# A change to a kernel

A Trainium2 kernel in raw Bass. Each change is traced through the code before it is run; then its result is given, and at the end why.

## The inputs

From the reference program:

~~~python
D_MODEL = 1024
BATCH = 1
SEQ = 2048
DEPTH = 2
DEC_BATCH = 8
DEC_SEQ = 1
PAST_LEN = 4096
PAGE_SIZE = 128
HEAD_DIM = 64
GROUP_W = D_MODEL // 4
CONV_W = GROUP_W
CONV_K = 3
RWKV_W = GROUP_W
RWKV_HEADS = RWKV_W // HEAD_DIM
LORA_W = 64
LORA_A = 64
RWKV_SHIFT_W = 3 * RWKV_W + LORA_W + LORA_A
MLA_HEADS = GROUP_W // HEAD_DIM
Q_RANK = 256
KV_RANK = 128
NOPE_DIM = 64
ROPE_DIM = 32
V_DIM = HEAD_DIM
MLA_W = MLA_HEADS * V_DIM
N_MEM = 256
MEM_HEADS = 4
MEM_W = MEM_HEADS * HEAD_DIM
D_MIX = CONV_W + RWKV_W + MLA_W + MEM_W
IN_SPLITS = (CONV_W, CONV_W, CONV_W, CONV_W, RWKV_SHIFT_W, RWKV_W, Q_RANK, KV_RANK, ROPE_DIM, MLA_W, MEM_W, MEM_W)
D_IN = 4 * CONV_W + RWKV_SHIFT_W + RWKV_W + Q_RANK + KV_RANK + ROPE_DIM + MLA_W + 2 * MEM_W
RWKV_SPLITS = (RWKV_W, RWKV_W, RWKV_W, LORA_W, LORA_A)
Q_BLOCK = 128
RMS_EPS = 1e-6
LNX_EPS = 64e-5
ROPE_BASE = 10000.0
DECAY_SCALE = 0.6065306597
MLA_SCALE = (NOPE_DIM + ROPE_DIM) ** -0.5
NEG_INF = -1e30
~~~

The reference program's inputs, by name, type and shape:

~~~text
x_prompt: float32 [1, 2048, 1024]
x_sample: float32 [8, 1, 1024]
cache_ckv: float32 [2, 320, 128, 128]
cache_krope: float32 [2, 320, 128, 32]
cache_mem_k: float32 [2, 8, 256, 4, 64]
cache_mem_v: float32 [2, 8, 256, 4, 64]
state_conv: float32 [2, 8, 2, 256]
state_rwkv_shift: float32 [2, 8, 896]
state_rwkv: float32 [2, 8, 4, 64, 64]
page_table: int32 [8, 32]
mem_prompt: float32 [1, 256, 1024]
pre_norm_g: float32 [2, 1024]
post_norm_g: float32 [2, 1024]
w_in: float32 [2, 1024, 3360]
w_out: float32 [2, 1024, 1024]
conv_w: float32 [2, 3, 256]
rwkv_mu: float32 [2, 896]
rwkv_w0: float32 [2, 256]
rwkv_w2: float32 [2, 64, 256]
rwkv_a0: float32 [2, 256]
rwkv_a2: float32 [2, 64, 256]
rwkv_k_k: float32 [2, 256]
rwkv_k_a: float32 [2, 256]
rwkv_r_k: float32 [2, 4, 64]
rwkv_lnx_g: float32 [2, 256]
rwkv_lnx_b: float32 [2, 256]
mla_q_norm_g: float32 [2, 256]
mla_w_uq: float32 [2, 256, 384]
mla_kv_norm_g: float32 [2, 128]
mla_w_uk: float32 [2, 128, 4, 64]
mla_w_uv: float32 [2, 128, 4, 64]
mem_norm_g: float32 [2, 1024]
w_mem_k: float32 [2, 1024, 256]
w_mem_v: float32 [2, 1024, 256]
~~~

## The kernel

This version passes the check below. Parts that the changes do not touch are left out, as marked.

~~~python
from contextlib import ExitStack
import concourse.bass as bass
import numpy as np
from concourse import mybir
F32 = mybir.dt.float32
BF16 = mybir.dt.bfloat16
I32 = mybir.dt.int32
ALU = mybir.AluOpType
ACT = mybir.ActivationFunctionType
AX = mybir.AxisListType.X
MULT, ADD, SUB, POW, MAX, MIN = ALU.mult, ALU.add, ALU.subtract, ALU.pow, ALU.max, ALU.min
P = 128
D = 1024
KD = D // P
L = 2
S = 2048
NS = 8
T = 256
NB = S // T
# ... lines 20 to 22 left out
NH = 4
PAST, PAGE, NPHYS = 4096, 128, 320
NPG = PAST // PAGE
R, RD, NOPE = 128, 32, 64
# ... lines 27 to 34 left out
GROUPS = [("wlal", 1792, 128), ("k", 1280, 256), ("r", 1024, 256), ("v", 1536, 256), ("ckv", 2432, 192),
          ("qd", 2176, 256), ("mq", 2848, 256), ("cx", 512, 256), ("cc", 256, 256), ("cb", 0, 256),
          ("cg", 768, 256), ("rg", 1920, 256), ("ag", 2592, 256), ("mg", 3104, 256)]
NG = len(GROUPS)
TILES = [(g, i, 128 * i, min(128, w - 128 * i)) for g, (_, _, w) in enumerate(GROUPS) for i in range((w + 127) // 128)]
NTILES = len(TILES)
BY_ACT = {"wlal", "k", "r", "v", "ckv", "qd", "mq", "cx"}
ACT_TILES = [t for t, x in enumerate(TILES) if GROUPS[x[0]][0] in BY_ACT]
LAST = [max(t for t, x in enumerate(TILES) if x[0] == g) for g in range(NG)]
DVE_TILES = [t for t, x in enumerate(TILES) if GROUPS[x[0]][0] not in BY_ACT]
OUT_ORDER = [0, 1, 4, 5, 6, 7, 2, 3]
PAIRS = [t for t, x in enumerate(TILES) if t < 17 and x[1] == 0 and GROUPS[x[0]][2] == 256]
NPAIR = len(PAIRS)
# ... lines 48 to 66 left out
def loads_of_slot(g):
    return 16 * sum(2 if GROUPS[q][1] == 0 else 1 for q in range(g % 2, g + 1, 2))
# ... lines 69 to 96 left out
class Block:
    def __init__(self, l, block, m=None, e=None):
        self.m, self.e = m, e
        self.l, self.block, self.prompt = l, block, block is not None
        self.px = l * IT + block + 1 if self.prompt else l * IT
        self.ot = l * IT + (block if self.prompt else NB)
        if self.prompt:
            self.it, self.ip, self.tok, self.n, self.tiles = l * NB + block, l * NB + block, block * T, T, 2
        else:
            self.n, self.tiles = NS, 1
        self.ns = NS if block == 0 else 0
        self.unit = l * NS + block - 1 if block else None
        self.steps = 0
        self.turns = self.prompt and block + 1 < NB
        self.last = self.prompt and block + 1 == NB
        self.bank = 0 if self.last else 4
        self.fast = bool(block)
        self.fp = l * (NB - 1) + block - 1 if self.fast else None
class Sig:
    def __init__(self, ctx, nc, name, n, base=0):
        self.h, self.n, self.base = ctx.enter_context(nc.semaphore(name)), n, base
    def at(self, it, k):
        return it * self.n + (k + self.base)
def build_program(nc, a):
    ctx = ExitStack()
    with ctx:
        def sb(name, shape, dt=F32):
            return ctx.enter_context(nc.sbuf_tensor(name, shape, dt))
        begun = []
        def sig(name, n, base=0):
            s = Sig(ctx, nc, name, n, base)
            if base:
                begun.append(s)
# ... lines 130 to 138 stand in the diff
        pr = sb("pr", [P, 7, T + 1])
        halo = sb("halo", [P, 7])
# ... lines 141 to 156 left out
        postg = sb("postg", [P, D])
        cs = sb("cs", [NOPE + RD, 2, T])
        xin = sb("xin", [P, 2, D])
# ... lines 160 to 185 left out
        PP = [ctx.enter_context(nc.psum_tensor(f"bank{i}", [P, 512], F32)) for i in range(8)]
        tsum = wout[:, :, :].rearrange("p a (b k t) -> p (a b) k t", b=2, k=KD // 2)
# ... lines 188 to 214 left out
        PTe = [[whole(t) for t in (T1, T2, T3, eP)],
               [pr[:, 2 * i:2 * i + 2, 1:1 + T].rearrange("p a (b q) -> p a b q", b=2) for i in range(3)] + [whole(Ls)]]
# ... lines 217 to 219 left out
        shn = Q96f[0:NS, 0:896]
        cvn = qr[0:2 * NS, 0, :]
# ... lines 222 to 228 stand in the diff
        pieces = [Gf[:, 0:1024], Gf[:, 1024:2048], KRf, Sm[:, :, :].rearrange("p a k -> p (a k)")]
        krg = OO[:, :, :].rearrange("p a t -> p (a t)")
# ... lines 231 to 238 left out
        woutq = [wout[:, 0, :], wout[:, 1, :], flat4(PT), flat4(XX)]
        woutd = [wout[:, 0, :], wout[:, 1, :]] + [winf[:, i * D:(i + 1) * D] for i in range(4)] \
            + [kv[:, 6144 + i * D:6144 + (i + 1) * D] for i in range(2)]
# ... lines 242 to 245 left out
        def small(o, k, rows=slice(0, P)):
            return kv[rows, 7680 + o:7680 + o + k * NS].rearrange("p (k b) -> p k b", b=NS)
# ... lines 248 to 257 left out
        def K(name, n=None, m=P):
            w = dict(CONSTS)[name] if n is None else n
# ... lines 260 to 265 left out
        mgram = K("mgram").rearrange("p (a q) -> p a q", a=3)
        mlev = K("mlev").rearrange("p (a q) -> p a q", a=6)
# ... lines 268 to 274 stand in the diff
        s_mw = sig("memory_weights_loaded", 32)
        s_vt = sig("vectors_transposed", 1)
# ... lines 277 to 279 left out
        s_mem = {n: sig("mem_" + n, c, int(n == "out")) for n, c in dict(ss=2, xn=2, tp=2, hT=1, kv=2, kvr=1, kt=1, out=64, pw=2, pr=2).items()}
# ... lines 281 to 294 left out
        s_wi = [sig(f"w_in_loaded{i}", loads_of_slot(NG - 2 + i)) for i in range(2)]
        s_pj = sig("projected", NTILES, base=1)
        s_pa = sig("projection_read", NTILES)
# ... lines 298 to 304 stand in the diff
        s_sac = sig("sample_scalar_steps_done", max(SAC.values()))
        s_spo = sig("sample_roots_done", 3)
        s_sbk = sig("sample_banks_read", 5)
        s_scs = sig("sample_rope_loaded", 48)
# ... lines 309 to 317 stand in the diff
        s_sqd = sig("squares_summed", 3)
        s_bor = sig("bonus_read", 1)
# ... lines 320 to 324 left out
        s_kc = sig("rotary_columns_copied", 1)
# ... lines 326 to 374 left out
        s_wou = sig("w_out_used", KD, base=1)
# ... lines 376 to 401 left out
        s_dxe = sig("decode_exponentials", 1)
# ... lines 403 to 409 stand in the diff
        def sample_rows(l):
            return xres[l, S:S + NS, :] if l else a["x_sample"][:, 0, :]
        blk = ctx.enter_context(nc.Block())
        def prompt_loop(eng, body, l):
            for m in range(NB // 2):
                for e in range(2):
                    body(Block(l, m * 2 + e, m, e), m, e)
# ... lines 417 to 435 left out
        def _(sp):
            for s in begun:
                sp.sem_inc(s.h, 1)
            sp.dma_start(cst[:, :], a["cst"]).then_inc(s_const.h, 16)
            sp.dma_start(fmask[:, :], a["fm"]).then_inc(s_const.h, 16)
            sp.wait_ge(s_const.h, 32)
            def memory_loads(l):
                sl = bass.ds(l, 1)
                sp.wait_ge(s_pj.h, s_pj.at(l * NB, 0))
                sp.dma_start(memx, a["mem_prompt"][0].rearrange("(t p) d -> p t d", p=P)).then_inc(s_mtl.h, 16)
                def rows(name, src):
                    n = dict(VECS)[name]
                    sp.dma_start(vecrow[VOFF[name]:VOFF[name] + n, :], src.rearrange("a (n p) -> (a n) p", p=P)).then_inc(s_lvl.h, 16)
                sp.wait_ge(s_vr.h, s_vr.at(l, 0))
                rows("pre", a["pre_norm_g"][sl, :])
                rows("conv", a["conv_w"][sl].rearrange("a k c -> a (k c)"))
                rows("mu", a["rwkv_mu"][sl, :])
                rows("w0", a["rwkv_w0"][sl, :])
                rows("a0", a["rwkv_a0"][sl, :])
                rows("kk", a["rwkv_k_k"][sl, :])
                rows("ka", a["rwkv_k_a"][sl, :])
                rows("rk", a["rwkv_r_k"][sl].rearrange("a h d -> a (h d)"))
                rows("lg", a["rwkv_lnx_g"][sl, :])
                rows("lb", a["rwkv_lnx_b"][sl, :])
                rows("qn", a["mla_q_norm_g"][sl, :])
                rows("kn", a["mla_kv_norm_g"][sl, :])
                rows("mn", a["mem_norm_g"][sl, :])
                wm = kv[:, 0:4096].rearrange("p (k n) -> p k n", k=KD)
# ... lines 464 to 469 left out
            for l in range(L):
                sl = bass.ds(l, 1)
                count = [0]
                def put(dst, src):
                    sp.dma_start(dst, src).then_inc(s_lw.h, 16)
# ... lines 475 to 478 left out
                def load_x(px, tok):
                    sp.wait_ge(s_xn.h, s_xn.at(px, 0))
                    if px == l * IT + 2:
                        sp.sem_inc(s_x.h, 16)
# ... lines 483 to 489 stand in the diff
                for p in (0, RD, NOPE):
                    sp.dma_start(scs[p:p + RD, :, :], csd[:, :, S:S + NS].rearrange("c p t -> p c t")).then_inc(s_scs.h, 16)
                put(postg[:, :], a["post_norm_g"][sl, :].broadcast_to([P, D]))
# ... lines 493 to 502 left out
                def block(B):
                    rope_rows(B)
                    for g in range(2 if B.block else 0, NG):
# ... lines 506 to 517 stand in the diff
                    for p in (0, NOPE):
                        sp.dma_start(cs[p:p + RD, :, 0:n], csd[:, :, bass.ds(tok, n)].rearrange("c p t -> p c t")).then_inc(s_cs.h, 16)
                def store_rows(ot, tok):
                    sp.wait_ge(s_of.h, s_of.at(ot, 1))
                    o = xres[l + 1:l + 2, bass.ds(tok, T), :].rearrange("a (t p) d -> p (a t) d", p=P)
                    sp.dma_start(o, xin[:, :, :]).then_inc(s_od.h, 16)
                def memory_rows(u, it):
                    sp.wait_ge(s_lvr.h, s_lvr.at(it, 1))
                    b = u % NS
                    sp.dma_start(dmk[:, :, :], a["cache_mem_k"][sl, b].rearrange("a (t p) h d -> p (a t) (h d)", p=P)).then_inc(s_dml.h, 16)
# ... lines 528 to 533 stand in the diff
                        sp.wait_ge(s_pj.h, s_pj.at(ip, LAST[g - 2] + 1))
# ... lines 535 to 541 stand in the diff
                        sp.wait_ge(s_wou.h, s_wou.at(it, 0))
                    elif i < 4 and last:
                        sp.wait_ge(s_pj.h, s_pj.at(ip, 25))
# ... lines 545 to 552 left out
                def prompt_block(B, m, e):
                    block(B)
                    if B.block + 1 < NB:
# ... lines 556 to 558 left out
                    if B.block + 1 < NB:
# ... lines 560 to 562 left out
                    if B.turns:
# ... lines 564 to 566 left out
                    sp.dma_start(xin[:, :, :], prompt_rows(l, B.tok)).then_inc(s_xl.h, 16)
                    for i in range(6, KD):
# ... lines 569 to 595 left out
                B = Block(l, None)
                if l + 1 < L:
# ... lines 598 to 606 left out
                sp.dma_start(xin[0:NS, 0, :], sample_rows(l)).then_inc(s_xl.h, 16)
            sp.wait_ge(s_od.h, L * IT * s_od.n + 1)
            sp.wait_ge(s_state.h, L * s_state.n + 1)
            sp.wait_ge(s_sts.h, L * s_sts.n)
            sp.wait_ge(s_co.h, L * NB * s_co.n + 1)
            sp.wait_ge(s_sco.h, L * s_sco.n)
            sp.wait_ge(s_mem["out"].h, L * s_mem["out"].n + 1)
        @blk.tensor
        def _(pe):
            def mm(out, lhsT, rhs, start=True, stop=True):
                return pe.matmul(out, lhsT, rhs, start=start, stop=stop, skip_group_check=True)
# ... lines 618 to 622 left out
            def turn_memory(l):
                for j in range(2):
                    pe.wait_ge(s_mem["xn"].h, s_mem["xn"].at(l, j + 1))
                    for dt in range(KD):
# ... lines 627 to 629 left out
            def turn_x(px, j, k=1, bank=6):
# ... lines 631 to 633 left out
                for dt in range(KD):
# ... lines 635 to 638 left out
            def tile(B, t, k0=0, k1=KD):
                g, i, c, f = TILES[t]
                bank = tile_bank(t)
                if k0 == 0:
                    if i == 0:
                        pe.wait_ge(s_wi[g % 2].h, s_wi[g % 2].at(B.ip, loads_of_slot(g)))
                    if f == 64:
                        pe.wait_ge(s_kc.h, s_kc.at(B.ip, 1))
                    if B.fast and t in (7, 8):
                        pe.wait_ge(s_pp.h, s_pp.at(B.fp, 2))
                    elif B.fast and t in (17, 18):
                        pe.wait_ge(s_pp.h, s_pp.at(B.fp, NPAIR))
# ... lines 651 to 661 left out
                        pe.wait_ge(s_pa.h, s_pa.at(B.ip, t - 1))
                if f == 64:
# ... lines 664 to 688 stand in the diff
                elif i in (2, 3, 5):
                    pe.wait_ge(s_pp.h, s_pp.at(B.fp, {2: 1, 3: 3, 5: 4}[i]))
                elif i == 4:
# ... lines 692 to 711 stand in the diff
                    pe.wait_ge(s_sbk.h, s_sbk.at(B.l, B.block))
                if B.fast:
# ... lines 714 to 737 left out
            def rest(B, n):
# ... lines 739 to 773 left out
                    else:
                        tile(B, 19 + (s - 34) // 8, (s - 34) % 8, (s - 34) % 8 + 1)
# ... lines 776 to 782 stand in the diff
                                  pr[r0:r0 + 64, 6, 1:1 + B.n])
                last.then_inc(s_lo.h, 1)
# ... lines 785 to 794 left out
            def rwkv_chunks(B):
                ip = B.ip
                if B.fast:
                    pe.wait_ge(s_pp.h, s_pp.at(B.fp, 6))
# ... lines 799 to 802 left out
                def natural(j):
# ... lines 804 to 806 left out
                    for p in range(2):
                        for i, src in enumerate((pr[:, 4 + p, 1 + j * P:1 + (j + 1) * P], Kt[:, p, j * P:(j + 1) * P],
                                                 Bp[:, p, j * P:(j + 1) * P])):
                            tr(PP[4 + p][:, i * P:(i + 1) * P], src, P)
# ... lines 811 to 822 left out
                def grams(j):
                    for p in range(2):
                        for col, src in ((0, Bp), (P, Kt)):
                            for c in range(2):
                                for h in range(2):
                                    last = mm(PP[2 * j + h][half(c), p * T + col:p * T + col + P], src[half(h), p, tok(j, c)],
# ... lines 829 to 1222 left out
            pe.wait_ge(s_const.h, 32)
            for l in range(L):
# ... lines 1225 to 1228 left out
                pe.wait_ge(s_mem["hT"].h, s_mem["hT"].at(l, 1))
# ... lines 1230 to 1282 left out
        def _(v):
# ... lines 1284 to 1294 left out
            def normalise_memory(l):
                for j in range(2):
                    v.wait_ge(s_mem["ss"].h, s_mem["ss"].at(l, j + 1))
                    last = v.tensor_scalar(st[:, 4 + j:5 + j], st[:, j:j + 1], 1.0 / D, EPS, MULT, ADD)
                    inverse_roots(s_mem["pw"], s_mem["pr"], last, l, j + 1)
# ... lines 1300 to 1302 left out
            def take_memory(l):
# ... lines 1304 to 1306 left out
                last.then_inc(s_mem["hT"].h, 1)
            def seen_tiles(B, k):
                v.wait_ge(s_pa.h, s_pa.at(B.ip, k))
            def token_sums(B):
                h = [[hT[:, a * 4:(a + 1) * 4, j * P:(j + 1) * P] for j in range(2)] for a in range(2)]
                v.wait_ge(s_hT.h, s_hT.at(B.px + 1, 2))
                v.wait_ge(s_wou.h, s_wou.at(B.ot, 6))
                v.tensor_tensor(tsum[:, 0], h[0][1], h[0][0], SUB)
                v.tensor_tensor(tsum[:, 2], h[1][1], h[0][1], SUB)
                drain()
                v.tensor_tensor(tsum[:, 1], h[1][1], tsum[:, 0], SUB)
                drain()
                v.tensor_tensor(tsum[:, 3], h[1][0], tsum[:, 1], SUB).then_inc(s_tc.h, 1)
            def take_pair(B, i, dst):
                t = PAIRS[i]
                X, Y = (PP[tile_bank(t + a)][:, :].rearrange("p (q t) -> p q t", q=4) for a in range(2))
                v.wait_ge(s_p1.h, s_p1.at(B.fp, i + 1))
                v.tensor_tensor(dst[:, 0, :].rearrange("p (a t) -> p a t", a=2), X[:, 1:3, :],
                                first[i % 2].unsqueeze(1).broadcast_to([P, 2, P]), ADD)
                drain()
                v.wait_ge(s_pj.h, s_pj.at(B.ip, t + 2))
                v.tensor_tensor(partial, Y[:, 0:2, :], dst[:, 0, P:T].unsqueeze(1).broadcast_to([P, 2, P]), ADD)
                drain()
                v.tensor_tensor(dst[:, 0, P:T], Y[:, 2, :], partial[:, 0, :], ADD)
                v.tensor_tensor(dst[:, 1, 0:P], Y[:, 3, :], partial[:, 1, :], ADD)
                v.tensor_tensor(dst[:, 1, P:T], Y[:, 0, :], partial[:, 1, :], ADD).then_inc(s_pp.h, 1)
                drain()
            def shift(B, a0, a1, seen):
                n = B.n
                if B.fast and a1 - a0 == 2:
                    take_pair(B, seen // 2 - 1, pr[:, a0:a1, 1:1 + n])
                else:
                    seen_tiles(B, seen)
                cur = pr[:, a0:a1, 1:1 + n]
                d = T3[:, 0:a1 - a0, 0:n]
                v.tensor_copy(halo[:, a0:a1], pr[:, a0:a1, n:n + 1].rearrange("p a o -> p (a o)"))
                v.tensor_tensor(d, pr[:, a0:a1, 0:n], cur, SUB)
# ... lines 1344 to 1347 left out
                v.tensor_copy(pr[:, a0:a1, 0:1], halo[:, a0:a1].unsqueeze(2)).then_inc(s_shift.h, 1)
                drain()
            def rwkv_prepare(B):
                it, n = B.it, B.n
                kx, rx, vx = (pr[:, i:i + 2, 1:1 + n] for i in (2, 0, 4))
# ... lines 1353 to 1362 left out
                    decode_memory_scores(B.unit)
                shift(B, 4, 6, 7)
# ... lines 1365 to 1371 stand in the diff
                for p in range(2):
                    v.tensor_tensor_scan(Ls[:, p, :], K("scan"), sw[:, p, :], 0.0, MULT, ADD)
                drain()
                v.tensor_tensor(T3[:, :, :], Ls[:, :, :], sw[:, :, :], SUB).then_inc(s_sg.h, 1)
                if B.fast:
# ... lines 1377 to 1393 left out
                if B.fast:
# ... lines 1395 to 1416 left out
                if B.fast:
# ... lines 1418 to 1426 left out
            def bonus(B):
                n = B.n
                v.wait_ge(s_sqd.h, s_sqd.at(B.it, 3))
                v.tensor_tensor(bon[:, :, 0:n], halves(3, n), pr[:, 4:6, 1:1 + n], MULT).then_inc(s_bor.h, 1)
# ... lines 1431 to 1437 left out
            def convolution_input(B):
                if not B.fast:
# ... lines 1440 to 1474 left out
            def rwkv_chunks(B):
# ... lines 1476 to 1480 left out
                for j in range(2):
# ... lines 1482 to 1496 left out
                    for c in range(2):
                        Q, X = slice(64 * c, 64 * c + 64), slice(64 - 64 * c, 128 - 64 * c)
# ... lines 1499 to 1501 left out
                    v.tensor_tensor(xi, K("id64").unsqueeze(1).broadcast_to([P, 2 * NH, 64]), xi, SUB).then_inc(s_grr.h, 1)
# ... lines 1503 to 1506 left out
                for lev in range(5):
# ... lines 1508 to 1514 left out
                    for j in range(2):
# ... lines 1516 to 1521 left out
                        v.tensor_tensor(XI[j][:, 0, 2:4, :], XI[j][:, 0, 2:4, :], d, SUB).then_inc(s_xxr.h, 1)
                    drain()
                for j in range(2):
                    for c in range(2):
                        Q = slice(64 * c, 64 * c + 64)
# ... lines 1527 to 1648 left out
            def sample_latents(B):
# ... lines 1650 to 1679 left out
                src = PP[1][:, 0:32].rearrange("p (h b) -> p b h", h=NH)
# ... lines 1681 to 1746 left out
            def sample_states(l, steps):
# ... lines 1748 to 1750 left out
                for i in steps:
                    spread(l, i)
                    v.wait_ge(s_spe.h, s_spe.at(l, SPE["spread"] + i))
                    for q in range(2):
                        rows = PP[q][:, :].rearrange("p (a j) -> p a j", j=64)
# ... lines 1756 to 1821 left out
            def decode_shift(n):
# ... lines 1823 to 1830 left out
                v.tensor_tensor(sd[:, 40:48].rearrange("p (t h) -> p t h", t=2), sd[:, 64:72].rearrange("p (t h) -> p t h", t=2),
                                PP[7][:, 404:408].unsqueeze(1).broadcast_to([P, 2, NH]), SUB).then_inc(s_dm2.h, 1)
# ... lines 1833 to 1846 left out
            def sample_memory(l):
                v.reciprocal(msum[:, :, :, :].rearrange("p b a h -> p (b a h)"), msum[:, :, :, :].rearrange("p b a h -> p (b a h)"))
                drain()
                for h in range(2):
                    H = slice(64 * h, 64 * h + 64)
# ... lines 1852 to 1865 left out
            v.wait_ge(s_const.h, 32)
# ... lines 1867 to 1946 left out
        def _(act):
            ctx.enter_context(nc.allow_non_contiguous_dma(reason="rows of small states"))
            act.wait_ge(s_const.h, 32)
            for l in range(L):
                sl, sn = bass.ds(l, 1), bass.ds(l + 1, 1)
                def memory_squares(l):
                    act.wait_ge(s_mtl.h, s_mtl.at(l, 16))
                    for j in range(2):
                        act.activation(junk[:, j * D:(j + 1) * D], memx[:, j, :], ACT.Square, accum_out=st[:, j:j + 1]).then_inc(s_mem["ss"].h, 1)
# ... lines 1956 to 1965 left out
                def sum_squares(px, tiles=2, out=flat3(OO)):
# ... lines 1967 to 1970 left out
                    for j in range(tiles):
                        if j:
                            act.drain()
                        act.activation(out[:, 0:D], rows_of(px)[:, j, :], ACT.Square, accum_out=st[:, j:j + 1]).then_inc(s_ss.h, 2 // tiles)
# ... lines 1975 to 1980 left out
                def take_h(px, j, cols, k=1, bank=6):
                    act.wait_ge(s_xt.h, s_xt.at(px, j + k))
                    w = cols.stop - cols.start
                    for dt in range(KD):
                        last = act.mul(hT[:, dt, cols], PP[bank + dt // 4][:, (dt % 4) * P:(dt % 4) * P + w], V("pre", dt))
# ... lines 1986 to 1988 left out
                def take_tile(B, t, o):
                    f = TILES[t][3]
                    bank = tile_bank(t)
                    act.wait_ge(s_pj.h, s_pj.at(B.ip, t + 1))
                    if f == 64:
                        if B.ns:
# ... lines 1995 to 2001 left out
                    if B.ns:
                        act.activation(sproj[0:f, t, :], PP[bank][0:f, T:T + NS], ACT.Copy)
                    tiles = {7: 7, 17: 9}.get(t, 1) if B.fast else 1
                    act.activation(o, PP[bank][0:o.shape[0], 0:T], ACT.Copy).then_inc(s_pa.h, tiles)
                def copy_first(B, i):
                    act.wait_ge(s_px.h, s_px.at(B.fp, i + 1))
                    if i >= 2:
                        act.wait_ge(s_pp.h, s_pp.at(B.fp, i - 1))
                    act.activation(first[i % 2], PP[tile_bank(PAIRS[i])][:, 0:P], ACT.Copy).then_inc(s_p1.h, 1)
                def begin(B):
                    it, n, w = B.it, B.n, min(B.n, P)
                    dst = {"wlal": pr[:, 6:7], "k": pr[:, 2:4], "r": pr[:, 0:2], "v": pr[:, 4:6], "qd": qd,
                           "mq": mq, "cx": cxs}
                    def take(name):
                        for t, (g, i, c, f) in enumerate(TILES):
                            if GROUPS[g][0] != name:
                                continue
                            if B.fast and t in PAIRS:
                                copy_first(B, PAIRS.index(t))
# ... lines 2021 to 2032 left out
                    def halves(bank, m, parts=P):
# ... lines 2034 to 2040 stand in the diff
                    take("k")
# ... lines 2042 to 2047 left out
                    for p in range(2):
                        act.activation(sw[:, p, 0:n], halves(4, n)[:, p, :], ACT.Tanh, bias=nvec[:, p:p + 1], scale=0.5)
                        last = act.activation(aa[:, p, 0:n], halves(5, n)[:, p, :], ACT.Tanh, bias=nvec[:, 2 + p:3 + p], scale=0.5)
                    last.then_inc(s_lor.h, 1)
# ... lines 2052 to 2106 left out
                def finish(B):
                    it, w = B.ot, min(B.n, P)
                    act.wait_ge(s_wou.h, s_wou.at(it, KD))
# ... lines 2110 to 2114 left out
                    if not B.prompt:
                        act.wait_ge(s_of.h, s_of.at(it, 1))
                        act.dma_start(xres[sn, S:S + NS, :].rearrange("a p d -> p (a d)"), xin[0:NS, 0, :]).then_inc(s_od.h, 16)
# ... lines 2118 to 2122 left out
                def block(B, m, e):
# ... lines 2124 to 2134 left out
                    def queries(i):
                        act.wait_ge(s_qp.h, s_qp.at(B.it, i + 1))
                        H = slice(2 * i, 2 * i + 2)
# ... lines 2138 to 2140 left out
                        act.activation(Q96[NOPE:NOPE + RD, H, :], x[NOPE + RD:P], ACT.Copy).then_inc(s_qpr.h, 1)
# ... lines 2142 to 2153 left out
                    def gate(x, g):
                        act.drain()
                        act.activation(g[:, :, :], x, ACT.Tanh, scale=0.5).then_inc(s_ge.h, 1)
# ... lines 2157 to 2176 left out
                    for out, src in ((a["ckv"], ckvN), (a["krope"], kro[:, :, :])):
                        act.dma_start(out[sl, bass.ds(B.tok, T), :].rearrange("a (t p) c -> p (a t) c", p=P), src).then_inc(s_co.h, 16)
# ... lines 2179 to 2252 left out
                    if B.turns:
# ... lines 2254 to 2271 left out
                def sample_gates():
                    act.wait_ge(s_sdv.h, s_sdv.at(l, SDV["shifted"]))
                    act.activation(sge, sproj[:, 19:27, :], ACT.Tanh, scale=0.5)
                    act.activation(spr[0:64, 6, :], spr[0:64, 6, :], ACT.Tanh).then_inc(s_sac.h, 1)
                    act.wait_ge(s_spe.h, s_spe.at(l, SPE["lora"]))
                    for p in range(2):
                        c = slice(p * NS, (p + 1) * NS)
                        act.activation(ssw[:, p, :], PP[0][:, c], ACT.Tanh, bias=nvec[:, p:p + 1], scale=0.5)
                        last = act.activation(saa[:, p, :], PP[1][:, c], ACT.Tanh, bias=nvec[:, 2 + p:3 + p], scale=0.5)
# ... lines 2281 to 2284 left out
                act.mul(nvec[:, 0:2], V("w0", 0, 2), 0.5)
                act.mul(nvec[:, 2:4], V("a0", 0, 2), 0.5)
# ... lines 2287 to 2293 stand in the diff
                sum_squares(px + 1, 2, junk)
                act.wait_ge(s_xt.h, s_xt.at(px, 2))
# ... lines 2296 to 2304 left out
                if l + 1 < L:
                    memory_squares(l + 1)
                finish(Block(l, None))
        @blk.gpsimd
        def _(pool):
# ... lines 2310 to 2312 left out
            pool.wait_ge(s_const.h, 32)
# ... lines 2314 to 2327 left out
            def x_roots(px, tiles=2):
                k = 2 // tiles
                for j in range(tiles):
# ... lines 2331 to 2333 left out
                    pool.tensor_scalar(st[:, 4 + j:5 + j], st[:, 4 + j:5 + j], 1.0 / D, EPS, MULT, ADD)
# ... lines 2335 to 2340 left out
            for l in range(L):
                def memory_roots(l):
                    for j in range(2):
                        root(s_mem["pw"], s_mem["pr"], l, j + 1, st[:, 4 + j:5 + j])
# ... lines 2345 to 2354 left out
                def gather(b, q):
                    dst, cache, g = (pieces[q], "cache_ckv", 16) if q < 4 else (krg, "cache_krope", 4)
# ... lines 2357 to 2384 stand in the diff
                        x_roots(B.px + 1)
                    pool.wait_ge(s_y.h, s_y.at(B.ip, 4))
                    for q in range(3):
                        gather(B.block, q)
# ... lines 2389 to 2396 stand in the diff
                        pool.tensor_tensor(sinv, sinv, mhalf[:, :].unsqueeze(2).broadcast_to([P, 2, NS]), POW).then_inc(s_spo.h, 1)
                    out_roots(B)
                prompt_loop(lambda: pool, block, l)
                if l + 1 < L:
                    memory_roots(l + 1)
                out_roots(Block(l, None))
    return nc
_OUTS = [("xres", (L + 1, S + T, D)), ("ckv", (L, S + NS, R)), ("krope", (L, S + NS, RD)),
         ("mem_k", (L, NM, 256)), ("mem_v", (L, NM, 256)), ("conv_p", (L, 2, 256)), ("conv_s", (L, NS, 2, 256)),
         ("shift_p", (L, 896)), ("shift_s", (L, NS, 896)), ("st_p", (L, NH, HD, HD)), ("st_s", (L, NS, NH, HD, HD))]
def kernel(**inputs):
# ... lines 2408 to 2413 left out
    arrays["cs"] = rope_tables()
    q, c = np.arange(P)[:, None], np.arange(P)[None, :]
    arrays["fm"] = np.where(c <= q, 0.0, NEG).astype(ml_dtypes.bfloat16)
    args = {k: nc.dram_tensor(f"in_{k}", x.shape, mybir.dt.from_np(x.dtype), kind="ExternalInput").ap()
# ... lines 2418 to 2423 stand in the diff
    return (g["xres"][L, :S][None], g["xres"][L, S:S + NS][:, None],
            g["ckv"][:, :S][:, None], g["ckv"][:, S:][:, :, None],
            g["krope"][:, :S][:, None], g["krope"][:, S:][:, :, None],
            g["mem_k"].reshape(L, 1, NM, NH, HD), g["mem_v"].reshape(L, 1, NM, NH, HD),
            g["conv_p"][:, None], g["conv_s"], g["shift_p"][:, None], g["shift_s"],
            g["st_p"][:, None], g["st_s"])
~~~

## The check

Each version is built for the chip and then run in the instruction-level simulator with its race detector on. The run must end, and the outputs must be finite and agree with the reference within bounds. A version can fail by a data race, a semaphore race, a deadlock, NaN or inf, wrong values, a read of memory that it has not written, or a refusal by the build. The simulator fills memory that was never written with NaN and refuses most reads of bytes that still belong to an earlier tile.

## Change 1, to the kernel above

~~~diff
--- before.py
+++ after.py
@@ -130,9 +130,8 @@
             return s
         cst = sb("cst", [P, NCONST])
         fmask = sb("fmask", [P, P], BF16)
-        win = sb("win", [P, 2, KD, 256])
+        win = sb("win", [P, 2, 7 * KD // 2 * P])
         wout = sb("wout", [P, 2, D])
-        wsum = sb("wsum", [P, 2, 3, KD // 2, P])
         hT = sb("hT", [P, KD, T + NS])
         sproj = sb("sproj", [P, NTILES, NS])
         mix = sb("mix", [P, 8, T])
@@ -222,7 +221,9 @@
         memx = hT[:, :, :].rearrange("p k t -> p (k t)")[:, 0:2 * D].rearrange("p (j d) -> p j d", j=2)
         xfirst = kv[:, 4096:6144].rearrange("p (j d) -> p j d", j=2)
         memT = kv[:, 8192:10240].rearrange("p (k n) -> p k n", k=KD)
-        winf = win[:, :, :, :].rearrange("p s k n -> p (s k n)")
+        winf = win[:, :, :].rearrange("p s n -> p (s n)")
+        win2 = [win[:, s, 0:KD * 256].rearrange("p (k n) -> p k n", k=KD) for s in range(2)]
+        win7 = [win[:, s, :].rearrange("p (m k n) -> p m k n", m=7, k=KD // 2) for s in range(2)]
         Gf = G[:, :, :, :].rearrange("p h a t -> p (h a t)")
         KRf = KR[:, :, :, :, :].rearrange("p a j k t -> p (a j k t)")
         XXf = XX[:, :, :, :].rearrange("p h a t -> p (h a t)")
@@ -268,7 +269,6 @@
         def bc(ap, shape):
             return ap.broadcast_to(shape)
         s_const = sig("const_loaded", 0)
-        s_xfill = sig("row_tile_filled", 0)
         s_lvl = sig("layer_vectors_loaded", 16 * len(VECS))
         s_lw = sig("layer_weights_loaded", 16 * 9)
         s_mtl = sig("memory_tokens_loaded", 16)
@@ -298,7 +298,9 @@
         s_px = sig("pair_first_bank_done", NPAIR)
         s_p1 = sig("pair_first_product_copied", NPAIR)
         s_pp = sig("pair_read", NPAIR)
-        s_ws = sig("weight_sums_ready", 4 * NPAIR)
+        s_ws = sig("weight_sums_ready", NPAIR)
+        s_wst = [sig(f"weight_sums_stored{i}", 0) for i in range(2)]
+        s_wy = [sig(f"pair_second_weights_loaded{i}", 16 * sum(p[0] % 2 == i for p in map(TILES.__getitem__, PAIRS))) for i in range(2)]
         s_tc = sig("token_sums_ready", 1)
         s_spe = sig("sample_products_done", max(SPE.values()))
         s_sdv = sig("sample_vector_steps_done", max(SDV.values()))
@@ -309,9 +311,8 @@
         s_sco = sig("sample_latents_written", 32)
         s_cv = sig("convolution_input_ready", 1)
         s_shift = sig("token_shift_done", 4)
-        s_th = sig("tanh_ready", 1)
         s_lo = sig("lora_done", 1)
-        s_lor = sig("lora_read", 1)
+        s_lor = sig("lora_scalar_steps_done", 2)
         s_sg = sig("decay_summed", 1)
         s_dec = sig("decay_factors_ready", 1)
         s_sq = sig("squares_ready", 3)
@@ -403,7 +404,15 @@
         s_dv = sig("decode_values_done", 1)
         s_dvc = sig("decode_values_copied", 1)
         s_dvt = sig("decode_values_joined", 1)
-        xres, csd = a["xres"], a["cs"]
+        xres, csd, wfast = a["xres"], a["cs"], a["wfast"]
+        def pair_of(g):
+            return PAIRS.index(LAST[g] - 1) if LAST[g] - 1 in PAIRS else None
+        def turn_of_slot(i):
+            return sum(TILES[PAIRS[q]][0] % 2 == TILES[PAIRS[i]][0] % 2 for q in range(i + 1))
+        STORED = [32 * sum(TILES[t][0] % 2 == s for t in PAIRS) for s in range(2)]
+        REPACKED = 16 * NPAIR
+        def stored(l, s, n):
+            return l * (STORED[s] + REPACKED) + n
         def prompt_rows(l, tok):
             rows = xres[l, tok:tok + T, :] if l else a["x_prompt"][0, tok:tok + T, :]
             return rows.rearrange("(t p) d -> p t d", p=P)
@@ -483,7 +492,7 @@
                     sp.dma_start(xin[:, :, :], prompt_rows(l, tok)).then_inc(s_x.h, 16)
                 sp.wait_ge(s_xn.h, s_xn.at(l * IT, 0))
                 if l == 0:
-                    sp.dma_start(xin[NS:P, 0, :], a["x_prompt"][0, 0:P - NS, :]).then_inc(s_xfill.h, 16)
+                    sp.dma_start(xin[NS:P, 0, :], a["x_prompt"][0, 0:P - NS, :]).then_inc(s_const.h, 16)
                     sp.dma_start(xin[0:NS, 0, :], sample_rows(l)).then_inc(s_x.h, 16)
                 else:
                     sp.sem_inc(s_x.h, 16)
@@ -506,12 +515,31 @@
                         if g == 3 and B.block:
                             store_rows(B.ot - 1, B.tok - T)
                         if g == 11:
+                            if not B.block:
+                                for s in range(2):
+                                    sp.wait_ge(s_wst[s].h, stored(l, s, STORED[s]))
                             out_weights(B.ot, B.ip, 0)
                             out_weights(B.ot, B.ip, 1)
                         if g == 6 and B.turns:
                             sp.wait_ge(s_od.h, s_od.at(B.ot, 0))
                             load_x(B.px + 1, B.tok + T)
+                        if not B.block and g >= 2 and pair_of(g - 2) is not None:
+                            store_sums(pair_of(g - 2))
                         in_weights(B.ip, g)
+                        if not B.block and g in (9, 10, 11):
+                            for i in {9: (0, 1), 10: (2, 3, 4), 11: (5, 6)}[g]:
+                                repack(i)
+                def store_sums(i):
+                    s = TILES[PAIRS[i]][0] % 2
+                    sp.wait_ge(s_ws.h, s_ws.at(l, i + 1))
+                    sp.dma_start(wfast[l, i, :, 4 * 512:7 * 512], win[:, s, 4 * 512:7 * 512]).then_inc(s_wst[s].h, 16)
+                    sp.dma_start(wfast[l, i, :, 2 * 512:3 * 512], wout[:, s, 0:512]).then_inc(s_wst[s].h, 16)
+                def repack(i):
+                    c = GROUPS[TILES[PAIRS[i]][0]][1]
+                    rows = a["w_in"][l, :, c:c + P].rearrange("(k p) n -> p k n", p=P)
+                    sp.dma_start(wfast[l, i, :, 0:2 * 512].rearrange("p (k n) -> p k n", n=P), rows).then_inc(s_wst[0].h, 16)
+                    rows = a["w_in"][l, D // 2:D, c + P:c + 2 * P].rearrange("(k p) n -> p k n", p=P)
+                    sp.dma_start(wfast[l, i, :, 3 * 512:4 * 512].rearrange("p (k n) -> p k n", n=P), rows).then_inc(s_wst[1].h, 16)
                 def rope_rows(B):
                     tok, n = B.tok, B.n
                     sp.wait_ge(s_kvd.h, s_kvd.at(B.it, 0))
@@ -528,6 +556,10 @@
                     sp.dma_start(dmv[:, :, :], a["cache_mem_v"][sl, b].rearrange("a (t p) h d -> p (a t) (h d)", p=P)).then_inc(s_dml.h, 16)
                 def in_weights(ip, g):
                     _, c0, w = GROUPS[g]
+                    i = pair_of(g)
+                    if ip % NB and i is not None:
+                        pair_weights(ip, g, i)
+                        return
                     if g < 2:
                         sp.wait_ge(s_pj.h, s_pj.at(ip - 1, LAST[NG - 2 + g] + 1) if ip % NB else s_pj.at(ip, 0))
                     else:
@@ -535,7 +567,23 @@
                     w = 160 if GROUPS[g][0] == "ckv" else w
                     src = a["w_in"][sl, :, c0:c0 + w].rearrange("a (k p) n -> p (a k) n", p=P)
                     for k0, k1 in ([(0, KD)] if c0 else [(1, KD), (0, 1)]):
-                        sp.dma_start(win[:, g % 2, k0:k1, 0:w], src[:, k0:k1, :]).then_inc(s_wi[g % 2].h, 16)
+                        sp.dma_start(win2[g % 2][:, k0:k1, 0:w], src[:, k0:k1, :]).then_inc(s_wi[g % 2].h, 16)
+                def pair_weights(ip, g, i):
+                    s, fp = g % 2, l * (NB - 1) + ip % NB - 1
+                    before = pair_of(g - 2) if g >= 2 else None
+                    if i == 0:
+                        for q in range(2):
+                            sp.wait_ge(s_wst[q].h, stored(l, q, STORED[q] + REPACKED))
+                    if g < 2:
+                        sp.wait_ge(s_pj.h, s_pj.at(ip - 1, LAST[NG - 2 + g] + 1))
+                    elif before is None:
+                        sp.wait_ge(s_pj.h, s_pj.at(ip, LAST[g - 2] + 1))
+                    else:
+                        sp.wait_ge(s_px.h, s_px.at(fp, before + 1))
+                    sp.dma_start(win[:, s, 0:3 * 512], wfast[l, i, :, 0:3 * 512]).then_inc(s_wi[s].h, 16)
+                    if before is not None:
+                        sp.wait_ge(s_pj.h, s_pj.at(ip, LAST[g - 2] + 1))
+                    sp.dma_start(win[:, s, 3 * 512:7 * 512], wfast[l, i, :, 3 * 512:7 * 512]).then_inc(s_wy[s].h, 16)
                 def out_weights(it, ip, i):
                     last = ip % NB == NB - 1
                     if i < 2:
@@ -664,25 +712,23 @@
                     for k in range(KD):
                         for j in range(2):
                             n = P + j * B.ns
-                            last = mm(PP[bank][64 * j:64 * j + 64, 0:n], win[:, g % 2, k, c:c + 64], hT[:, k, j * P:j * P + n], k == 0, k == KD - 1)
+                            last = mm(PP[bank][64 * j:64 * j + 64, 0:n], win2[g % 2][:, k, c:c + 64], hT[:, k, j * P:j * P + n], k == 0, k == KD - 1)
                     last.then_inc(s_pj.h, 1)
                     return
                 for k in range(k0, k1):
-                    last = mm(PP[bank][0:f, 0:T + B.ns], win[:, g % 2, k, c:c + f], hT[:, k, 0:T + B.ns], k == 0, k == KD - 1)
+                    last = mm(PP[bank][0:f, 0:T + B.ns], win2[g % 2][:, k, c:c + f], hT[:, k, 0:T + B.ns], k == 0, k == KD - 1)
                 if k1 == KD:
                     last.then_inc(s_pj.h, 1)
             def pair(B, i):
                 t = PAIRS[i]
                 g = TILES[t][0]
-                w, x, s = win[:, g % 2], hT, wsum[:, (B.fp * NPAIR + i) % 2]
-                halfK = KD // 2
+                w, halfK = win7[g % 2], KD // 2
                 X, Y = tile_bank(t), tile_bank(t + 1)
                 def product(bank, q, weights, tokens):
                     for k in range(halfK):
                         last = mm(PP[bank][:, q * P:(q + 1) * P], weights[:, k, :], tokens[:, k, :], k == 0, k == halfK - 1)
                     return last
-                A = [[w[:, a * halfK:(a + 1) * halfK, f * P:(f + 1) * P] for a in range(2)] for f in range(2)]
-                H = [[x[:, a * halfK:(a + 1) * halfK, j * P:(j + 1) * P] for j in range(2)] for a in range(2)]
+                H = [[hT[:, a * halfK:(a + 1) * halfK, j * P:(j + 1) * P] for j in range(2)] for a in range(2)]
                 pe.wait_ge(s_wi[g % 2].h, s_wi[g % 2].at(B.ip, loads_of_slot(g)))
                 if i == 1:
                     pe.wait_ge(s_pa.h, s_pa.at(B.ip, 1))
@@ -692,20 +738,17 @@
                     pe.wait_ge(s_pa.h, s_pa.at(B.ip, 9))
                 elif i == 6:
                     pe.wait_ge(s_rw.h, s_rw.at(B.it, 1))
-                n = B.fp * NPAIR + i
-                product(X, 0, A[0][0], H[0][0])
-                product(X, 1, A[0][1], H[1][0])
+                product(X, 0, w[:, 0], H[0][0])
+                product(X, 1, w[:, 1], H[1][0])
                 if i == 0:
                     pe.wait_ge(s_tc.h, s_tc.at(B.fp, 1))
-                pe.wait_ge(s_ws.h, 4 * n + 2)
-                product(X, 2, s[:, 0], tsum[:, 1]).then_inc(s_px.h, 1)
+                product(X, 2, w[:, 2], tsum[:, 1]).then_inc(s_px.h, 1)
                 decode(B.unit, t)
-                product(Y, 3, A[1][1], tsum[:, 3])
-                product(Y, 0, A[1][0], tsum[:, 0])
-                pe.wait_ge(s_ws.h, 4 * n + 3)
-                product(Y, 1, s[:, 1], tsum[:, 2])
-                pe.wait_ge(s_ws.h, 4 * n + 4)
-                product(Y, 2, s[:, 2], H[1][1]).then_inc(s_pj.h, 2)
+                pe.wait_ge(s_wy[g % 2].h, s_wy[g % 2].at(B.fp, 16 * turn_of_slot(i)))
+                product(Y, 3, w[:, 3], tsum[:, 3])
+                product(Y, 0, w[:, 4], tsum[:, 0])
+                product(Y, 1, w[:, 5], tsum[:, 2])
+                product(Y, 2, w[:, 6], H[1][1]).then_inc(s_pj.h, 2)
                 decode(B.unit, t + 1)
             def project(B):
                 if 1 <= B.block <= 5:
@@ -776,7 +819,7 @@
                 B.steps += n
             def lora(B):
                 pe.wait_ge(s_of.h, s_of.at(B.ot, 0))
-                pe.wait_ge(s_th.h, s_th.at(B.it, 1))
+                pe.wait_ge(s_lor.h, s_lor.at(B.it, 1))
                 for r0, bank in ((0, 4), (64, 5)):
                     for p in range(2):
                         last = mm(halves(bank, B.n)[:, p, :], w2a2[r0:r0 + 64, p * P:(p + 1) * P],
@@ -1365,7 +1408,7 @@
                 if B.block:
                     decode_max(B.unit)
                     decode_shift(B.unit)
-                v.wait_ge(s_lor.h, s_lor.at(it, 1))
+                v.wait_ge(s_lor.h, s_lor.at(it, 2))
                 v.tensor_scalar(s_, s_, 0.5, 0.5, MULT, ADD)
                 v.tensor_scalar(a_, a_, 0.5, 0.5, MULT, ADD)
                 drain()
@@ -2034,7 +2077,7 @@
                         return PP[bank][0:parts, :].rearrange("p (a t) -> p a t", a=2)[:, :, 0:m]
                     def tanh():
                         act.wait_ge(s_shift.h, s_shift.at(it, 1))
-                        act.activation(pr[0:64, 6, 1:1 + n], pr[0:64, 6, 1:1 + n], ACT.Tanh).then_inc(s_th.h, 1)
+                        act.activation(pr[0:64, 6, 1:1 + n], pr[0:64, 6, 1:1 + n], ACT.Tanh).then_inc(s_lor.h, 1)
                     take("wlal")
                     if not B.block:
                         tanh()
@@ -2287,7 +2330,7 @@
                 act.drain()
                 px = l * IT
                 act.wait_ge(s_mem["tp"].h, s_mem["tp"].at(l, 2))
-                act.wait_ge(s_xfill.h, 16)
+                act.wait_ge(s_const.h, 48)
                 sum_squares(px, 1, junk)
                 normalise(px, 0, 2)
                 act.wait_ge(s_xn.h, s_xn.at(px, 2))
@@ -2357,28 +2400,29 @@
                     pool.indirect_dma_start(dst, None, a[cache].rearrange("l n (g k) r -> (l n g) (k r)", g=g),
                                             bass.IndirectOffsetOnAxis(ap=idc[:, q, b:b + 1], axis=0)).then_inc(s_dg[q].h, 16)
                 def weight_sums(B, i):
-                    g, n = TILES[PAIRS[i]][0], B.fp * NPAIR + i
-                    w, s, q = win[:, g % 2], wsum[:, n % 2], 4
-                    A = [[w[:, a * q:(a + 1) * q, f * P:(f + 1) * P] for a in range(2)] for f in range(2)]
-                    pool.wait_ge(s_wi[g % 2].h, s_wi[g % 2].at(B.ip, loads_of_slot(g)))
-                    if i >= 2:
-                        pool.wait_ge(s_pj.h, s_pj.at(B.ip, PAIRS[i - 2] + 2))
+                    g = TILES[PAIRS[i]][0]
+                    s, q, n = g % 2, KD // 2, turn_of_slot(i)
+                    A = [[win2[s][:, a * q:(a + 1) * q, f * P:(f + 1) * P] for a in range(2)] for f in range(2)]
+                    second = wout[:, s, 0:512].rearrange("p (k n) -> p k n", k=q)
+                    pool.wait_ge(s_wi[s].h, s_wi[s].at(B.ip, loads_of_slot(g)))
+                    if n == 1:
+                        pool.wait_ge(s_pj.h, s_pj.at(B.ip, 0))
                     else:
-                        pool.wait_ge(s_pj.h, s_pj.at(B.ip - 1, 17))
-                    pool.tensor_tensor(A[1][0], A[1][0], A[1][1], ADD).then_inc(s_ws.h, 1)
+                        pool.wait_ge(s_wst[s].h, stored(l, s, 32 * (n - 1)))
+                    pool.tensor_tensor(win7[s][:, 4], A[1][0], A[1][1], ADD)
                     pool.drain()
-                    pool.tensor_tensor(s[:, 0], A[1][0], A[0][0], SUB).then_inc(s_ws.h, 1)
+                    pool.tensor_tensor(second, win7[s][:, 4], A[0][0], SUB)
                     pool.drain()
-                    pool.tensor_tensor(s[:, 1], A[1][1], s[:, 0], SUB).then_inc(s_ws.h, 1)
-                    pool.tensor_tensor(s[:, 2], A[0][1], s[:, 0], SUB).then_inc(s_ws.h, 1)
+                    pool.tensor_tensor(win7[s][:, 5], A[1][1], second, SUB)
+                    pool.tensor_tensor(win7[s][:, 6], A[0][1], second, SUB).then_inc(s_ws.h, 1)
                 def block(B, m, e):
-                    if B.fast:
-                        weight_sums(B, 1)
-                        weight_sums(B, 2)
+                    if not B.block:
+                        for i in range(3):
+                            weight_sums(B, i)
                     pool.wait_ge(s_wi[0].h, s_wi[0].at(B.ip, loads_of_slot(4)))
-                    pool.tensor_copy(win[:, 0, :, 160:176], win[:, 0, :, 144:160])
-                    pool.tensor_copy(win[:, 0, :, 176:192], win[:, 0, :, 128:144]).then_inc(s_kc.h, 1)
-                    if B.fast:
+                    pool.tensor_copy(win2[0][:, :, 160:176], win2[0][:, :, 144:160])
+                    pool.tensor_copy(win2[0][:, :, 176:192], win2[0][:, :, 128:144]).then_inc(s_kc.h, 1)
+                    if not B.block:
                         for i in range(3, NPAIR):
                             weight_sums(B, i)
                     if B.turns:
@@ -2389,8 +2433,6 @@
                     pool.wait_ge(s_mo.h, s_mo.at(B.ip, 1))
                     gather(B.block, 3)
                     gather(B.block, 4)
-                    if B.turns:
-                        weight_sums(Block(l, B.block + 1), 0)
                     step = {0: SDV["roots"], 1: SDV["key_roots"], 4: SDV["variance"]}
                     if B.block in step:
                         pool.wait_ge(s_sdv.h, s_sdv.at(l, step[B.block]))
@@ -2418,6 +2460,7 @@
             for k, x in arrays.items()}
     for k, shape in _OUTS:
         args[k] = nc.dram_tensor(f"out_{k}", shape, F32, kind="ExternalOutput").ap()
+    args["wfast"] = nc.dram_tensor("wfast", (L, NPAIR, P, 7 * KD // 2 * P), F32, kind="Internal").ap()
     build_program(nc, args)
     r = run_bass_kernel_spmd(nc, [{f"in_{k}": x for k, x in arrays.items()}], core_ids=[0])
     g = {k: r.results[0][f"out_{k}"] for k, _ in _OUTS}
~~~

### Trace

1. The diff in order.
 - `win` becomes `[P, 2, 3584]` and `wsum` goes; views `win2` (first 2048 floats of a slot) and `win7` (seven 512-float pieces) appear.
 - `s_xfill` goes; its DMA now raises `s_const`.
 - `s_ws` counts 7 per layer; `s_wst[0..1]` (n=0) and `s_wy[0..1]` are new.
 - `s_th` merges into `s_lor` (n=2).
 - `wfast`, `pair_of`, `turn_of_slot`, `STORED`, `REPACKED`, `stored` are new.
 - SP `block`: waits on `s_wst` at g==11, `store_sums`, `repack`.
 - SP `in_weights`/`pair_weights`: loads packed pieces from `wfast`.
 - PE `tile` and `pair`: read `win2`/`win7`, wait on `s_wy`.
 - PE, DVE, ACT: `s_lor` at 1 and 2; ACT waits `s_const` 48.
 - Pool `weight_sums`: block 0 only, writes `win7` pieces 4 to 6 and `wout[:, s, 0:512]`.
 - A DRAM tensor `wfast` of kind Internal.

2. Space. Old: `win` 2·8·256·4 = 16384 bytes plus `wsum` 2·3·4·128·4 = 12288, together 28672. New `win`: 2·3584·4 = 28672. No growth. Pieces 4 to 6 lie at floats 2048 to 3583, and `win2` ends at 2047, so a fresh `in_weights` load does not touch the sums.

3. `s_const`. Can the third +16 meet a wait for 32 in place of a constant load? SP executes `sp.wait_ge(s_const.h, 32)` before the fill DMA is issued, so both constant loads have landed first. The 48 then needs all three. This closes.

4. `s_lor`. The tanh and the last lora activation both run on ACT, whose queue is strict FIFO. PE `lora` waits for 2·it+1, met only by tanh, since the second increment reads banks that `lora` fills. DVE waits for 2·it+2. This closes.

5. Groups and slots. TILES by number: wlal 0, k 1–2, r 3–4, v 5–6, ckv 7–8, qd 9–10, mq 11–12, cx 13–14, cc 15–16, cb from 17. So PAIRS = [1,3,5,9,11,13,15], groups 1,2,3,5,6,7,8. Slot 0 holds pairs 1, 4, 6; slot 1 holds pairs 0, 2, 3, 5. STORED = [96, 128], REPACKED = 112. `store_sums` raises its own slot's semaphore by 32; each `repack` raises both by 16. Totals per layer are 208 and 240, agreeing with the base of `stored`.

6. SP's order in block 0 of layer 0. `store_sums(pair_of(g - 2))` comes before `in_weights(g)`: pair 0 at g=3, 1 at g=4, 2 at g=5, 3 at g=7, 4 at g=8, 5 at g=9, 6 at g=10. `repack` follows `in_weights`: pairs 0,1 at g=9; 2,3,4 at g=10; 5,6 at g=11. The g==11 wait stands at the top of its trip, thus after the g=9 and g=10 repacks have been issued.

7. Pool `weight_sums`, first trips. Pair 0: n=1, it waits for `s_pj.at(ip, 0)`. Pair 1: slot 0, n=1, the same. Pair 2: slot 1, n=2, it waits for `s_wst[1]` >= 32; only pair 0's two stores can have been issued to supply that, since the next slot-1 store waits for `s_ws` at 3. Pair 5: n=4, it waits for 96, the sum from pairs 0, 2 and 3; the first repack follows `store_sums(5)`, which waits for `s_ws` at 6, hence after this wait. Slot 1 closes on Pool.

8. Pool, last trip. Pair 6: slot 0, n=3, it waits for `stored(l, 0, 64)`, meant as pairs 1 and 4 stored. Could repacks stand in? SP issues `store_sums(4)` at g=8, then at g=9 waits for `s_ws` at 6 and for `s_pj`, neither of which says that the pair 4 store has landed. It then issues `repack(0)` and `repack(1)`, each +16 on `s_wst[0]`. Pair 1 gives 32 and those two give 32: 64 without any increment from pair 4. The Trainium skill (DMA page) states that completion is not FIFO per issuing engine. So on the count alone different increments could meet this wait; but Pool first waits on `s_wi[0]` for the group 8 load, which SP issues after pair 4's stores, and the same page says that an increment lands only after every earlier write from its SDMA engine, so pair 4's stores have landed by then.

9. The g==11 wait: `sp.wait_ge(s_wst[s].h, stored(l, s, STORED[s]))`. For slot 0 it asks for 96. Issued by then: stores 1, 4, 6, six DMAs of 16 = 96, and repacks 0 to 4, five of 16 = 80; 176 in all can arrive. Any six of eleven completions satisfy it. Does an intervening wait retire the repacks or the stores? Between g=9 and g=11 SP waits on `s_ws` and, through `in_weights`, on `s_pj`; the printed lines hold no wait on `s_wst`. Even taken in issue order the count reads 32, 64, 80, 96 after `repack(1)`, before either DMA of `store_sums(6)`. For slot 1 it asks for 128 of 128 + 80 possible. The Trainium skill (DMA page) warns of exactly this: two DMAs in flight sharing a semaphore let a later one's completions fill the count of an earlier one.

10. What that wait protects: `out_weights(B.ot, B.ip, 0)` and `1` write `wout[:, 0, :]` and `wout[:, 1, :]`, whose first 512 floats `store_sums` reads as a source. After a premature pass these writes can be issued while the read of pair 6's second piece is in flight, ordered behind it only by SP's queue. The `s_wou` wait at `at(it, 0)` counts uses of output weights and does not concern the stores. A data race is thus not a sure consequence of the ambiguous wait.

11. The full wait in `pair_weights`, `stored(l, q, STORED[q] + REPACKED)`, asks for 208 and 240, everything issued in that layer, so `wfast` is complete before it is read. That one closes.

12. `pair_weights` destinations. The first DMA writes pieces 0 to 2 after `s_px` of the previous pair in the slot, and PE reads exactly pieces 0 to 2 before its `s_px` increment; the second writes pieces 3 to 6 after `s_pj`. Can the `s_wy` waits be ambiguous? Slot 1's count 16·turn needs that turn's load, and each next load waits for the preceding pair's `s_pj`, or for `LAST[g - 2] + 1` when a single group lies between, so only one is outstanding. This closes.

13. Operands. Pool's inputs and outputs are SBUF, legal for it. Piece 2 is stored from `wout[:, s, 0:512]`, pieces 4 to 6 from `win`, and pieces 0, 1 and 3 by `repack`; k-order in pieces 0 and 1 is the eight 128-row tiles of the first column half, matching A[0][0] and A[1][0] as the replaced `pair` used them. Piece 3 takes rows from D//2 and the second column half, matching A[1][1]. Drains separate Pool's dependent sums. The values are right when the order holds.

14. Weighing. Arithmetic, space and `wfast` contents close. The certain fault is that store and repack completions share `s_wst`, so SP's 96 and 128 can be met by different increments; this is in the structure on every schedule. An early write to `wout` follows only from that early pass. The forecast is a semaphore race, with a data race on `wout` as the next likeliest report.

Verdict before the run: it fails with a semaphore race (chance of passing: 5 in 100).

### Result

The version failed with a semaphore race.

~~~text
SemaphoreRace: SP (I-167) waits for semaphore $141 weight_sums_stored0 >= 96, which can be met by SP (I-150) (incremented it to 80), SP (I-152) (incremented it to 96) and also by SP (I-161) (incremented it to 160), SP (I-163) (incremented it to 176): on hardware the wait may pass after either.
~~~

## Trying a fix

Steps 8 and 9 found it: `repack` raises the same `s_wst` as `store_sums`, so I-167's wait for 96 can take 160 and 176 instead. Repacks must follow both full store waits. Moving them after `g == 11` covers 96, 128 and Pool's 64 without another semaphore.

~~~diff
--- before.py
+++ after.py
@@ -527,6 +527,6 @@
                             store_sums(pair_of(g - 2))
                         in_weights(B.ip, g)
-                        if not B.block and g in (9, 10, 11):
-                            for i in {9: (0, 1), 10: (2, 3, 4), 11: (5, 6)}[g]:
+                        if not B.block and g in (11, 12, 13):
+                            for i in {11: (0, 1), 12: (2, 3, 4), 13: (5, 6)}[g]:
                                 repack(i)
                 def store_sums(i):
~~~

At the `g == 11` wait only the stores have been issued, exactly 96 and 128 per layer, so every increment is needed. Pool's wait for 64 precedes `store_sums(6)` and so all repacks. Totals stay 208 and 240, before block 1 prefetches pair 0. No semaphore or memory is added. The remaining risk is a second fault in the reuse of `win` or `wout`, which rests partly on left-out lines. Chance of passing: 85 in 100.

The patched version passed the check.

The run confirms that `repack` at `g` 11 to 13, behind both store waits, passes with the totals 208 and 240 unchanged; the patched version was not run on a chip. The patch cures the fault by order. It gives up issuing repacks at `g` 9 and 10, while stores may be in flight. The forecast left the reuse of `win` and `wout` partly to left-out lines, and no report came from there.

## Why change 1 failed

A wait for at least a count proves that given DMAs landed only if no other increment can stand in for theirs. An increment that the wait does not count is safe when it is ordered after the wait or after the counted increments; the early repacks were ordered after neither. The Trainium skill's DMA page bears this out for DMAs in flight on one semaphore. Before the change three of the four sums of a pair stayed in `wsum` and the first in `win`, and `wout` was not a DMA source for them.

The trace in hindsight. Step 9 decided it, on 96 against 176. Step 13 is false in "matching A[0][0] and A[1][0]": the list is indexed by column half first, so the first column half is `A[0][0]` and `A[0][1]`, the operands that the old `pair` used. The packing is still right. Step 9 is also too wide in "Any six of eleven completions satisfy it": Pool's wait for 32 before pair 4 had already taken both completions of pair 1, and its wait for the group 8 load, issued after pair 4's stores, both of pair 4, so the choice was two of the other seven, as the two increments in each set of the message show, and that is still ambiguous. Step 10 takes the body of `out_weights` partly from left-out lines. The message names neither Pool's wait for 64 in step 8 nor the 128 on slot 1; only the second was ambiguous in the code, and the patched version does not have that ambiguity, since no repack is issued before the `g == 11` wait. The data race on `wout` was not reported by any run.

To carry over. When a change puts two streams of DMAs on one semaphore, add up every increment that can be issued before each wait is met: a wait below that total can be met by the other stream's completions, unless the waiter already knows that the increments it counts have landed, or each increment that it does not count is ordered after those that it counts.
